# A change to a kernel

A Trainium2 kernel in Tile. Each change is traced through the code before it is run; then its result is given, and at the end why.

## The inputs

From the reference program:

~~~python
D_MODEL = 1024
BATCH = 1
SEQ = 1024
DEPTH = 1
CTX_LEN = 256
GRID_W = 64
D_MIX = D_MODEL
W_A = D_MIX // 4
W_B = D_MIX // 4
W_C = D_MIX // 4
W_D = D_MIX - W_A - W_B - W_C
MLSTM_HEADS = 4
MLSTM_HD = W_A // MLSTM_HEADS
MLSTM_CHUNK = 64
SGU_GROUPS = 4
SGU_GD = W_B // SGU_GROUPS
SGU_CHUNK = 128
CONV_WIDTH = 31
CONV_PAD = CONV_WIDTH // 2
S5_P = 16
S5_GROUPS = W_D // S5_P
S5_N = 64
D_FF = -(-8 * D_MODEL // (3 * 256)) * 256
ALPHA = (2 * DEPTH) ** 0.25
BETA = (8 * DEPTH) ** -0.25
LN_EPS = 1e-5
OFF_B = 4 * W_A + 4 * MLSTM_HEADS
OFF_C = OFF_B + 2 * W_B
OFF_D = OFF_C + 2 * W_C
P_IN = OFF_D + W_D
kernel_name = 'hybrid_parallel_mlstm_sgu_conv_s5_dit'
_first_inputs = setup_inputs
_narrow_inputs = setup_inputs
~~~

The reference program's inputs, by name, type and shape:

~~~text
x: float32 [1, 1024, 1024]
c: float32 [1, 1024]
ctx: float32 [1, 256, 1024]
c_ctx: float32 [1024]
w_mod: float32 [1, 1024, 6144]
b_mod: float32 [1, 6144]
w_in: float32 [1, 1024, 2320]
mlstm_gate_bias: float32 [1, 16]
mlstm_norm_w: float32 [1, 256]
sgu_ln_w: float32 [1, 256]
sgu_ln_b: float32 [1, 256]
sgu_w: float32 [1, 4, 128, 128]
sgu_b: float32 [1, 4, 128]
conv_w: float32 [1, 31, 256]
conv_b: float32 [1, 256]
conv_ln_w: float32 [1, 256]
conv_ln_b: float32 [1, 256]
s5_a_re: float32 [1, 2, 16, 64]
s5_a_im: float32 [1, 2, 16, 64]
s5_log_dt: float32 [1, 2, 16]
s5_b_re: float32 [1, 16, 64, 16]
s5_b_im: float32 [1, 16, 64, 16]
s5_c_re: float32 [1, 16, 16, 64]
s5_c_im: float32 [1, 16, 16, 64]
s5_d: float32 [1, 256]
s5_glu_w: float32 [1, 256, 256]
s5_glu_b: float32 [1, 256]
w_out: float32 [1, 1024, 1024]
ln1_w: float32 [1, 1024]
ln1_b: float32 [1, 1024]
w_ffn_in: float32 [1, 1024, 5632]
w_ffn_out: float32 [1, 2816, 1024]
ln2_w: float32 [1, 1024]
ln2_b: float32 [1, 1024]
~~~

## The kernel

This version passes the check below. Parts that the changes do not touch are left out, as marked.

~~~python
import itertools
import math
from contextlib import ExitStack
import numpy as np
import concourse.bass as bass
import concourse.tile as tile
from concourse import mybir
F32 = mybir.dt.float32
F32R = mybir.dt.float32r
I32 = mybir.dt.int32
AF = mybir.ActivationFunctionType
ALU = mybir.AluOpType
MUL, ADD, SUB, MAX, MIN = ALU.mult, ALU.add, ALU.subtract, ALU.max, ALU.min
MAGIC = 12582912.0
def bc(ap, shape):
    return ap.to_broadcast(shape)
class Env:
    pass
class Slices:
    def __init__(self, t):
        self.t, self.o = t, 0
    def __call__(self, shape, rows=128):
        n = 1
        for s in shape:
            n *= s
        x = self.t[0:rows, self.o:self.o + n]
        self.o += n
        assert self.o <= self.t.shape[1]
        if len(shape) == 2:
            x = x.rearrange("p (a b) -> p a b", b=shape[1])
        elif len(shape) == 3:
            x = x.rearrange("p (a b c) -> p a b c", b=shape[1], c=shape[2])
        return x
# ... lines 34 to 50 left out
def s5_pre(e, pool, tab):
    nc = e.nc
    v, a, pe = nc.vector, nc.scalar, nc.tensor
    S = Env()
    par = pool.tile([128, 568], F32, name="s5par")
# ... lines 56 to 59 left out
    cut, cut2 = (Slices(pool.tile([128, 1280], F32, name="s5U", tag="s5U", bufs=2)) for _ in range(2))
# ... lines 61 to 63 left out
    def t16(n, keep=False):
        return pool.tile(C16, F32, name=n) if keep else cut([16])
# ... lines 66 to 77 left out
    v.tensor_scalar(ph, ph, inv, None, op0=MUL)
    hi, lo = t16("s5hi"), t16("s5lo")
    v.tensor_scalar(hi, ph, 3072.0, 3072.0, op0=ADD, op1=SUB)
    v.tensor_tensor(lo, ph, hi, op=SUB)
    S.hi8, S.lo8 = t16("s5hi8", True), t16("s5lo8", True)
    f8 = t16("s5f8")
# ... lines 84 to 88 left out
    PS = [128, 16, 9]
# ... lines 90 to 95 left out
    v.tensor_tensor(f, f, n, op=SUB)
    v.tensor_tensor(n, lidx, bc(lo[:, :, None], PS), op=MUL)
    v.tensor_tensor(f, f, n, op=ADD)
    a.activation(s1, f, AF.Sin, scale=math.pi)
    a.activation(s2, f, AF.Sin, scale=math.pi / 2)
    S.pr, S.pi = pool.tile(PS, F32, name="s5pr"), pool.tile(PS, F32, name="s5pi")
# ... lines 102 to 128 left out
    S.Bb = pool.tile([128, 2, 2, 8, 16], F32, name="s5Bb")
    BS = [128, 8, 16]
    tb = pool.tile([128, 8, 16], F32, name="s5tb", tag="s5TT")
# ... lines 132 to 140 left out
    S.dd = pool.tile([32, 8, 16], F32, name="s5dd")
    v.tensor_tensor(S.dd, bc(dsk[:, :, None], [32, 8, 16]), bc(e.dl16[0:32, None, :], [32, 8, 16]), op=MUL)
    return S
NP = 2
def s5_unit_tables(e, S, u, tp, wp):
# ... lines 146 to 148 left out
    WT = tp.tile([128, NP, 2, 2, 128], F32, name="s5W", tag="s5W")
    V = tp.tile([128, 2, 2, NP, 9, 16], F32, name="s5V", bufs=2)
    WS = [128, NP, 8, 16]
    VS = [128, NP, 9, 16]
    for d in range(2):
        dp = slice(d * 8 + P0, d * 8 + P0 + NP)
        pr, pi = S.pr[:, dp, :], S.pi[:, dp, :]
        if d == 0:
            prw, piw = pr[:, :, 7::-1], pi[:, :, 7::-1]
        else:
            prw, piw = pr[:, :, 0:8], pi[:, :, 0:8]
        prw, piw = bc(prw[:, :, :, None], WS), bc(piw[:, :, :, None], WS)
        Br, Bi = (bc(S.Bb[:, d, i, P0:P0 + NP, None, :], WS) for i in range(2))
        wr, wi, t1 = (wp.tile(WS, F32, name=f"s5{x}", tag=f"s5{x}") for x in ("S0", "S1", "tc"))
# ... lines 163 to 166 left out
        t2 = wp.tile(WS, F32, name="s5tc", tag="s5tc")
# ... lines 168 to 180 left out
        t1, t2 = (wp.tile(VS, F32, name=f"s5t{x}", tag=f"s5t{x}") for x in "ab")
# ... lines 182 to 184 left out
        t1, t2 = (wp.tile(VS, F32, name=f"s5t{x}", tag=f"s5t{x}") for x in "ab")
# ... lines 186 to 189 left out
    BD = e.mx.tile([128, 4, NP, 32], F32, name="cxn", tag="cxn")
# ... lines 191 to 194 left out
    TT = wp.tile([32, NP, 15, 16], F32, name="s5TT", tag="s5TT")
    for pp in range(NP // 2):
        ps = e.ps("b")
        for x in range(2):
            P = pp * 2 + x
# ... lines 200 to 211 left out
    dr = e.dram.tile([32, NP, 240], F32, name="s5dr")
    e.dma(dr, TT.rearrange("p P l q -> p P (l q)"))
    M = tp.tile([128, NP, 2, 128], F32, name="s5M", tag="s5M", bufs=2)
# ... lines 215 to 218 left out
    Ec = tp.tile([128, 2, NP, 160], F32, name="s5Ec")
    Es = tp.tile([128, 2, NP, 2, 160], F32, name="s5Es")
    for d in range(2):
        f, n = Es[:, d, :, 1], wp.tile([128, NP, 160], F32, name="s5ta", tag="s5ta")
# ... lines 223 to 238 left out
    T = Env()
    T.WT, T.V, T.M, T.Ec, T.Es = WT, V, M, Ec, Es
    return T
def s5_unit(e, S, T, u, U, Yg, wp):
# ... lines 243 to 246 left out
    for P in range(NP):
        SS = []
        for d in range(2):
            dp = d * 8 + P0 + P
            ps = e.ps("b")
            X = ps[:, 0:320].rearrange("p (r c) -> p r c", r=2)
# ... lines 253 to 256 left out
            t1, t2, s = (wp.tile([128, 2, 160], F32, name=f"s5{x}", tag=f"s5{x}") for x in ("r1", "r2", "sc"))
            Ec, Es = T.Ec[:, d, P, None, :], T.Es[:, d, P]
            if d:
                X = X[:, :, ::-1]
# ... lines 261 to 267 left out
            SD = wp.tile([128, 2, 128], F32, name=f"s5S{d}", tag=f"s5S{d}")
            q1, q2 = (wp.tile([128, 2, 128], F32, name=f"s5{x}", tag=f"s5{x}") for x in ("r2", "sc"))
            v.tensor_tensor(q1, t1[:, :, w], bc(Ec[:, :, w], [128, 2, 128]), op=MUL)
            v.tensor_tensor(q2, t1[:, :, w], Es[:, :, w], op=MUL)
            v.tensor_tensor(SD if d == 0 else SD[:, :, ::-1], q1, q2[:, ::-1], op=SUB)
            SS.append(SD)
        for d in range(2):
# ... lines 275 to 287 left out
def s5_out(e, Yg, y0, yT, gw, gb, wp):
# ... lines 289 to 296 left out
    for m in range(2):
        for half in range(2):
# ... lines 299 to 302 left out
            sg = wp.tile([128, 512], F32, name="s5sg", tag="s5M", bufs=2)
            a.activation(sg, ps, AF.Sigmoid, bias=gb[:, m:m + 1])
            v.tensor_tensor(yT[:, m, half * 512:(half + 1) * 512], y0[m][:, half * 512:(half + 1) * 512], sg, op=MUL)
NEG = -1.0e30
HO = (0, 2, 1, 3)
def mlstm_consts():
# ... lines 309 to 312 left out
    for b in (0, 64):
        for h in range(4):
            for i in range(10):
                r = b + h * 10 + i
                sel1[r, i] = 1
                sel2[r, i * 4 + HO.index(h)] = 1
                dl[r, HO.index(h)] = 1
                if i == 0:
                    rst[:, r] = NEG
# ... lines 322 to 325 left out
def mlstm_gates(e, Gk, page, kp):
    nc = e.nc
    v, a, pe = nc.vector, nc.scalar, nc.tensor
    G = Env()
    N = 104
# ... lines 331 to 342 left out
    IF = cut([2, 128])
# ... lines 344 to 347 left out
    I, F = IF[0:N, 0], IF[0:N, 1]
# ... lines 349 to 382 left out
    G.dec = kp.tile([128, 2, 2, 10], F32, name="mdec")
# ... lines 384 to 389 left out
    Q = cut([3, 128])
    nc.gpsimd.memset(Q, 0.0)
    hl = kp.tile([128, 4, 128], F32R, name="mhl", tag="mD", bufs=3)
    hi, lo, nh, nl = (hl[0:N, i] for i in range(4))
    v.tensor_copy(hi, av)
    v.tensor_tensor(lo, av, hi.bitcast(F32), op=SUB)
    v.tensor_scalar(nh, A, -1.0, None, op0=MUL)
    v.scalar_tensor_tensor(nl, A, -1.0, nh.bitcast(F32), op0=MUL, op1=SUB)
    G.AL, G.R = [], []
    for d in range(2):
        q = slice(d * 64, d * 64 + 40)
        R = (lambda x: x) if d == 0 else (lambda x: x[:, ::-1])
# ... lines 402 to 404 left out
        AL = kp.tile([128, 128], F32R, name=f"mAL{d}")
        RR = kp.tile([128, 4, 128], F32R, name=f"mR{d}")
        nc.gpsimd.memset(AL.bitcast(F32), 0.0)
        nc.gpsimd.memset(RR.bitcast(F32), 0.0)
        for x, (s1, s2) in enumerate(((hi, nh), (lo, nl))):
            o = slice(x * 64, x * 64 + 40)
            v.tensor_copy(R(AL[o]), s1[q].bitcast(F32))
            src = s2[q].bitcast(F32)
            src = src if d == 0 else src[:, ::-1]
            v.tensor_tensor(RR[o], bc(src[:, None, :], [40, 4, 128]), bc(e.dl4[q, :, None], [40, 4, 128]), op=MUL)
        G.AL.append(AL)
# ... lines 416 to 419 left out
    G.TW = kp.tile([128, 3, 2, 40], F32, name="mTW")
    for d in range(2):
        pv = ps[:, 0:3 * N].rearrange("p (i n) -> p i n", i=3)[:, :, d * 64:d * 64 + 40]
        if d == 0:
            a.activation(G.TW[:, :, d], pv, AF.Exp)
        else:
            pv, tv = (x.rearrange("p i (h c) -> p i h c", h=4) for x in (pv, G.TW[:, :, d]))
            for i in range(3):
# ... lines 428 to 430 left out
def mlstm_states(e, G, kxc, vxc, kT, vx, C, wp):
    nc = e.nc
    v, a, pe = nc.vector, nc.scalar, nc.tensor
    C0 = wp.tile([128, 2, 2, 65], F32, name="mC0", tag="mC0")
    def delta(ps, d, i, k, vv):
        if d:
            i = 1 - i if i < 2 else 11 - i
        ke = wp.tile([128, 4, 64], F32, name="mke", tag="mtmp", bufs=2)
        v.tensor_tensor(ke, k.rearrange("p (h k) -> p h k", h=4),
                        bc(G.TW[:, 0, d].rearrange("p (h c) -> p h c", h=4)[:, :, i:i + 1], [128, 4, 64]), op=MUL)
        for h in range(4):
            hh = h % 2
            pe.matmul(ps[hh * 64:hh * 64 + 64, h // 2, d, :], lhsT=ke[:, h, :], rhs=vv[:, h, :], start=True, stop=True)
    def bank():
        return e.ps("b")[:, 0:260].rearrange("p (r d x) -> p r d x", r=2, d=2)
    def step(o, prev, d, i, add):
        for r in range(2):
            v.scalar_tensor_tensor(o[:, r], prev[:, r], G.dec[:, r, d, i:i + 1], add[:, r], op0=MUL, op1=ADD)
    for i in range(2):
        ps = bank()
        for d in range(2):
            j = i if d == 0 else 1 - i
            delta(ps, d, i, kxc[:, j], vxc[:, j])
            if i == 0:
                v.tensor_copy(C0[:, :, d], ps[:, :, d])
            else:
                step(C[:, 7 * d, :, d], C0[:, :, d], d, i, ps[:, :, d])
    for c in range(8):
# ... lines 459 to 472 left out
def mlstm_chunk(e, G, c, qT, kT, vx, hb, wp):
# ... lines 474 to 476 left out
    S = [e.ps("a") for _ in range(2)]
    for r in range(2):
        for hh in range(2):
            q = slice(hh * 64, hh * 64 + 64)
            pe.matmul(S[hh][:, r * 128:(r + 1) * 128], lhsT=kT[q, r, tk], rhs=qT[q, r, tk], start=True, stop=True)
    step = lambda d: 2 + c if d == 0 else 9 - c
    D = []
    for d in range(2):
# ... lines 485 to 492 left out
        D.append(wp.tile([128, 4, 128], F32, name="mD", tag="mD", bufs=3))
        a.activation(D[d].rearrange("p h t -> p (h t)"), ps, AF.Exp)
    for d in range(2):
        for hh in range(2):
            P = D[d][:, hh * 2:hh * 2 + 2]
            v.tensor_tensor(P, S[hh][:, 0:256].rearrange("p (r t) -> p r t", r=2), P, op=MUL)
    tmp = wp.tile([128, 2, 4, 65], F32, name="mtmp", tag="mtmp", bufs=2)
    I = [e.ps("a") for _ in range(2)]
# ... lines 501 to 514 left out
    r = wp.tile([128, 2, 2, 2], F32, name="mr")
# ... lines 516 to 520 left out
    t2 = wp.tile([128, 8, 64], F32, name="mt2", tag="mD", bufs=3)
# ... lines 522 to 524 left out
def mlstm_norm(e, hb, sq, c0, nw, sig, yT, wp, NC=4):
    nc = e.nc
    v, a, pe = nc.vector, nc.scalar, nc.tensor
    K = NC * 4
    X = hb.rearrange("p c h d -> p (c h) d")
    mu = wp.tile([128, K], F32, name="mmu")
# ... lines 531 to 545 left out
def sgu_consts(e, lnb, bsb, wsT, B):
    v, a, pe = e.nc.vector, e.nc.scalar, e.nc.tensor
    ps = e.ps("c")
    for g in range(4):
        pe.matmul(ps[(g % 2) * 64:(g % 2) * 64 + 64, (g // 2) * 128:(g // 2 + 1) * 128],
                  lhsT=bc(e.one, [128, 64]), rhs=wsT[:, g, :], start=True, stop=True)
    for j in range(2):
        v.scalar_tensor_tensor(B[:, j], ps[:, j * 128:(j + 1) * 128], lnb[:, j:j + 1], bsb[:, j], op0=MUL, op1=ADD)
def ln_stats(e, srcs, wp, tag, n):
    v = e.nc.vector
    st = wp.tile([128, len(srcs), 6], F32, name=f"{tag}st")
    mv = wp.tile([128, len(srcs), 2], F32, name=f"{tag}mv")
    for i, s in enumerate(srcs):
        v.bn_stats(st[:, i], s)
        v.bn_aggr(mv[:, i], st[:, i])
    e.nc.scalar.activation(mv[:, :, 1], mv[:, :, 1], AF.Sqrt, bias=e.eps)
    v.reciprocal(mv[:, :, 1], mv[:, :, 1])
    v.scalar_tensor_tensor(mv[:, :, 0], mv[:, :, 0], -1.0, mv[:, :, 1], op0=MUL, op1=MUL)
    return mv
def sgu_norm(e, gv, c0, wp):
    mv = ln_stats(e, [gv[:, c0 + i] for i in range(4)], wp, "g", 256)
    for i in range(4):
        g = gv[:, c0 + i]
        e.nc.scalar.activation(g, g, AF.Identity, scale=mv[:, i, 1:2], bias=mv[:, i, 0:1])
def sgu_mix(e, vn, h, wsT, B, lnw, yT, wp):
    v, pe = e.nc.vector, e.nc.tensor
    for j in range(2):
# ... lines 573 to 578 left out
        t = wp.tile([128, 4, 128], F32, name="gwl", tag="gwl")
# ... lines 580 to 583 left out
def conv_sums(e, wc, ws):
    v = e.nc.vector
    v.tensor_tensor(ws[:, :, 0:15], wc[:, :, 0:30:2], wc[:, :, 1:31:2], op=ADD)
    v.tensor_copy(ws[:, :, 15], wc[:, :, 30])
def conv_taps(e, ap, j, wc, ws, bcol, p0, p1):
# ... lines 589 to 599 left out
    for k in range(16):
        o = xo[:, :, 0:32] if k == 15 else p1
        v.scalar_tensor_tensor(o, xo[:, :, k:k + 32], ws[:, j, k:k + 1], p1, op0=MUL, op1=ADD if k else SUB)
def conv_norm(e, x, y, q, lnw, lnb, wp):
    v, a, pe = e.nc.vector, e.nc.scalar, e.nc.tensor
# ... lines 605 to 611 left out
    xn = wp.tile([128, 2, 256], F32, name="cxn")
# ... lines 613 to 621 left out
D = 1024
DFF = 2816
NFF = DFF // 128
ALPHA = 2.0 ** 0.25
PASSES = ((0, 0), (0, 1), (1, 0))
CST = (("ident", 128), ("jrow", 160), ("dl16", 16), ("dl4", 4), ("rst", 104),
       ("sel1", 10), ("sel2", 40), ("maskf", 128), ("maskb", 128))
VEC = (("b1", "b_mod", 0, 16), ("b2", "b_mod", 16, 24), ("mnw", "mlstm_norm_w", 0, 2), ("glw", "sgu_ln_w", 0, 2),
       ("glb", "sgu_ln_b", 0, 2), ("cb", "conv_b", 0, 2), ("clw", "conv_ln_w", 0, 2), ("clb", "conv_ln_b", 0, 2),
       ("gb", "s5_glu_b", 0, 2), ("l1w", "ln1_w", 0, 8), ("l1b", "ln1_b", 0, 8))
TCOLS = tuple((n, c + b * 128) for n, c, nb in (("q", 0, 2), ("k", 256, 2), ("o", 768, 2), ("u", 1040, 2), ("ca", 1552, 2),
                                                ("cg", 1808, 2), ("d", 2064, 2)) for b in range(nb))
def layout(x):
# ... lines 635 to 638 left out
    g["cols"] = f(np.concatenate([kp(x["c"]), kp(x["c_ctx"])] + [kp(x[src][0])[:, k0:k0 + nk] for _, src, k0, nk in VEC]
                               + [np.tile(np.eye(32, 2, dtype=np.float32), (4, 1))], 1))
# ... lines 641 to 660 left out
    g["wo"] = f(x["w_out"][0].reshape(4, 2, 128, 2, 512).transpose(3, 0, 2, 1, 4))
    g["w2"] = f(x["w_ffn_out"][0].reshape(NFF // 2, 2, 128, 2, 512).transpose(1, 3, 2, 0, 4).reshape(4, 128, NFF // 2, 512))
    g["w2k"] = f(x["w_ffn_out"][0].reshape(NFF // 2, 2, 128, 2, 512).transpose(0, 2, 1, 3, 4).reshape(NFF // 2, 128, 4, 512))
    return g
def const_table():
    c = mlstm_consts()
    c["ident"] = np.eye(128, dtype=np.float32)
    c["jrow"] = np.tile(np.arange(160, dtype=np.float32), (128, 1))
    c["dl16"] = np.tile(np.eye(16, dtype=np.float32), (8, 1))
    return np.ascontiguousarray(np.concatenate([c[n] for n, _ in CST], 1))
ORDER = """ctx_v ctx_k conv_in.0 conv_in.1 conv_w val gates key states query chunk.0 chunk.3 chunk.2 sgu_v mod.0 chunk.1 sgu_w out_gate mod.1
norm.0 mod.2 chunk.4 norm.2 taps.1 sgu_u gate1 sgu.0 taps.0 conv_n.0 conv_n.1 chunk.5 chunk.6 chunk.7 sgu.1 norm.6 conv_n.2
conv_n.3 norm.4"""
def body(tc, A, out):
# ... lines 675 to 679 left out
    with st:
        cp = st.enter_context(tc.tile_pool(name="const", bufs=1))
        pg = st.enter_context(tc.tile_pool(name="pages", bufs=9))
        sg = st.enter_context(tc.tile_pool(name="stage", bufs=2))
        pp = st.enter_context(tc.tile_pool(name="psum", bufs=1, space=bass.MemoryType.PSUM))
        e.dram = st.enter_context(tc.tile_pool(name="dram", bufs=2, space=bass.MemoryType.DRAM))
        banks = {"mm": 3, "a": 2, "b": 2, "c": 1}
        e.ps = lambda tag: pp.tile([128, 512], F32, name=tag, tag=tag, bufs=banks[tag])
        ps_mm = lambda: e.ps("mm")
        page = lambda shape, dt=F32: pg.tile(shape, dt, name="pg", tag="pg")
        e.tmp = lambda shape, n: sg.tile(shape, F32, name=n, tag=n)
        ld = nc.sync.dma_start
        def e_dma(o, i, slow=False):
            if slow:
                return gp.dma_start(o, i, allow_slow_non_contiguous=True)
            return nc.sync.dma_start(o, i)
        e.dma = e_dma
        cols = cp.tile([128, 88], F32, name="cols")
        ld(cols, A["cols"])
        cst = cp.tile([128, sum(n for _, n in CST)], F32, name="cst")
# ... lines 700 to 704 left out
        oz = cp.tile([128, 3], F32, name="oz")
# ... lines 706 to 709 left out
        ccol = cp.tile([128, 16], F32, name="ccol")
# ... lines 711 to 717 left out
        mx = tc.alloc_tile_pool(name="mx", bufs=1, side="right")
        e.mx = mx
        s5 = tc.alloc_tile_pool(name="s5", bufs=1)
        modc = s5.tile([128, 16, 2], F32, name="modc")
        mc = modc.rearrange("p (a j) s -> p a j s", a=2)
        b1 = col["b1"].rearrange("p (a j) -> p a j", a=2)
        def wload(src, nk, width):
            raw = sg.tile([128, nk, width], F32, name="raw", tag="raw")
            ld(raw, src)
            return raw
        def quarter_slot(shape, dt):
            return sg.tile(shape, dt, name="whl", tag="whl", bufs=4)
        def split2(hi, lo, r):
            with tc.high_priority():
                a.copy(hi, r)
                v.tensor_tensor(lo, r, hi.bitcast(F32), op=SUB)
        def wsplit(raw, scale=None, pool_tag=None):
            nk, width = raw.shape[1:]
            if scale is not None:
                gp.tensor_tensor(raw, raw, scale, op=MUL)
            n = nk if pool_tag else nk // 2
            hls = []
            for k in range(0, nk, n):
                hl = (pool_tag or quarter_slot)([128, 2, n, width], F32R)
                split2(hl[:, 0], hl[:, 1], raw[:, k:k + n])
                hls.append(hl)
            return lambda wi, k: hls[k // n][:, wi, k % n]
        def wtile(src, nk, width, **kw_):
            return wsplit(wload(src, nk, width), **kw_)
# ... lines 747 to 749 left out
        def projT(W, halves, rhs, cps=None, mm=None, ks=range(8), acc=None, first=True, last=True):
            ps, cpt = acc or ({h: (mm or ps_mm)() for h in halves}, e.ps("a") if cps else None)
            for i, k in enumerate(ks):
                for n, (wi, hi) in enumerate(PASSES):
                    f = dict(start=(first and i == 0 and n == 0), stop=(last and i == len(ks) - 1 and n == 2))
                    for h in halves:
                        pe.matmul(ps[h], lhsT=W(wi, k), rhs=rhs(hi, h, k), **f)
                    if cps:
                        pe.matmul(cpt[:, 0:256], lhsT=W(wi, k), rhs=cps(hi, k), **f)
            return ps, cpt
        def projK(Ws, lhs, ps):
            for k in range(8):
                for n, (wi, hi) in enumerate(PASSES):
                    pe.matmul(ps, lhsT=lhs(hi, k), rhs=Ws[k // 4](wi, k % 4),
                              start=(k == 0 and n == 0), stop=(k == 7 and n == 2))
        hc = [page([128, 8, 256], F32R), mx.tile([128, 8, 256], F32R, name="yd", tag="yd")]
        H = [[None] * 4 for _ in range(2)]
        Hr = lambda hl, h, k: H[hl][k // 2][:, k % 2, h * 512:(h + 1) * 512]
        hcr = lambda hl, k: hc[hl][:, k]
        c32 = s5.tile([128, 8, 32], F32, name="c32", tag="s5M", bufs=2)
        v.memset(c32, 0.0)
        a.activation(c32[:, :, 0:2], cols[:, 0:16].rearrange("p (s k) -> p k s", s=2), AF.Silu)
        xs = mx.tile([128, 3, D], F32, name="xt", tag="ap")
        cx, ws, Wd = {}, {}, []
        def arrive(k):
            if k % 3 == 2:
                ws[k] = [s5.tile([128, 4, 256], F32, name="s5W", tag="s5W"), s5.tile([128, 4, 256], F32, name="s5V", bufs=2)]
            else:
                w = mx.tile([128, 8, 256], F32, name="vx", tag="vx") if k % 3 else s5.tile([128, 8, 256], F32, name="s5Yg", tag="s5Yg")
# ... lines 779 to 787 left out
            cx[k] = s5.tile([128, 256], F32, name=n, tag=n)
# ... lines 789 to 792 left out
        def mods(k):
            pm = e.ps("b")
            for n in range(2):
                for g in range(4):
                    pe.matmul(pm[g * 32:(g + 1) * 32, 0:256], lhsT=c32[:, n * 4 + g, :], rhs=ws[k][n][:, g],
                              start=(n == 0), stop=(n == 1))
            mrow[k] = e.tmp([128, 512], "hs")
            a.copy(mrow[k][:, 0:256], pm[:, 0:256])
        def modulate(k):
# ... lines 802 to 806 left out
            if k % 2 == 0:
                for hl in range(2):
                    H[hl][k // 2] = page([128, 2, D], F32R)
            for s_, x, hi, lo in ((0, xs[:, k % 3], H[0][k // 2][:, k % 2], H[1][k // 2][:, k % 2]),
                                  (1, cx[k], hc[0][:, k], hc[1][:, k])):
                a.activation(x, x, AF.Identity, scale=modc[:, 8 + k, s_:s_ + 1], bias=modc[:, k, s_:s_ + 1])
                a.copy(hi, x)
                v.tensor_tensor(lo, x, hi.bitcast(F32), op=SUB)
        acc = [(dict(enumerate(e.ps(t) for t in tags)), e.ps(c)) for tags, c in ((("mm", "mm"), "a"), (("mm", "a"), "c"))]
        zero = e.tmp([128, 512], "hs")
        gp.memset(zero, 0.0)
        pw = e.ps("b")
        def warm(n):
            for _ in range(n):
                pe.matmul(pw, lhsT=zero[:, 0:128], rhs=zero, start=True, stop=True)
        def products(b, k):
            projT(Wd[b], (0, 1), Hr, hcr, ks=(k,), acc=acc[b], first=(k == 0), last=(k == 7))
        with tc.manual_schedule():
            for k in range(3):
                arrive(k)
# ... lines 827 to 847 left out
        S = s5_pre(e, s5, A["s5p"])
# ... lines 849 to 852 left out
        kxc = mx.tile([128, 2, 256], F32, name="kxc", tag="kxc")
        vxc = mx.tile([128, 2, 4, 65], F32, name="vxc", tag="vxc")
        Gk = cp.tile([128, 10, 16], F32, name="Gk")
        gbias = cp.tile([128, 16], F32, name="gbias")
        gp.dma_start(gbias, A["mlstm_gate_bias"].to_broadcast([128, 16]))
        wvg = lambda: [wtile(A["wv"][kh], 4, 272) for kh in range(2)]
        def evac_vg(ps, vdst, j):
            a.copy(vdst[:, :, 0:64], ps[:, 0:256].rearrange("p (h x) -> p h x", h=4))
            gp_ones(vdst)
            v.tensor_tensor(Gk[:, j], ps[:, 256:272], gbias, op=ADD)
        def gp_ones(vdst):
            gp.memset(vdst[:, :, 64:65], 1.0)
        def mod_acc(acc, wt, c0):
            n = acc.shape[-1]
            for k in range(8):
                w = wt()
                ld(w, wm[k * 128:(k + 1) * 128, c0:c0 + n])
                if k:
                    v.scalar_tensor_tensor(acc, w, ccol[:, k:k + 1], acc, op0=MUL, op1=ADD)
                else:
                    v.tensor_scalar(acc, w, ccol[:, k:k + 1], None, op0=MUL)
        m2c = cp.tile([128, 24], F32, name="m2c")
        def mod_late(groups, acc_, wt, tag):
            for i in groups:
                acc = acc_()
                mod_acc(acc, wt, (4 + i) * 512)
                ps = e.ps(tag)
                for j in range(4):
                    pe.matmul(ps[:, j:j + 1], lhsT=acc[:, j * 128:(j + 1) * 128], rhs=e.one, start=True, stop=True)
                v.tensor_tensor(m2c[:, i * 4:i * 4 + 4], ps[:, 0:4], col["b2"][:, i * 4:i * 4 + 4], op=ADD)
        U = []
        zd = e.dram.tile([2, 128, 8, 192], F32, name="zd")
        for b in range(2):
            zs = s5.tile([128, 8, 160], F32, name="s5zs", tag=("s5Yg", "s5V")[b], bufs=b + 1)
# ... lines 887 to 892 left out
            Ub = s5.tile([128, 8, 192], F32, name="s5U", bufs=2)
# ... lines 894 to 897 left out
        Yg = s5.tile([128, 8, 256], F32, name="s5Yg", tag="s5Yg")
        NU = 8 // NP
        T = T0
        for u in range(NU):
            s5_unit(e, S, T, u, Ug, Yg, s5)
            if u < NU - 1:
                T = s5_unit_tables(e, S, u + 1, s5, s5)
        gw = s5.tile([128, 2, 256], F32, name="s5gw", tag="s5TT")
        gp.dma_start(gw, A["s5_glu_w"][0].rearrange("(k p) m -> p k m", p=128))
        y["d"] = mx.tile([128, 2, 1024], F32, name="yd", tag="yd")
        s5_out(e, Yg, [s5.tile([128, 1024], F32, name="s5U", bufs=2) for _ in range(2)], y["d"], gw, col["gb"], s5)
        s5.release()
        step = {}
        def do(f):
            step[f.__name__] = f
            return f
        X = Env()
        @do
        def ctx_k():
            Wk = [wtile(A["wk"][kh], 4, 256) for kh in range(2)]
            for j in range(2):
                ps = ps_mm()
                projK(Wk, ctxl(j), ps[:, 0:256])
                a.activation(kxc[:, j], ps[:, 0:256], AF.Copy, scale=0.125)
        @do
        def ctx_v():
            Wv = wvg()
            for j in range(2):
                ps = ps_mm()
                projK(Wv, ctxl(j), ps[:, 0:272])
                evac_vg(ps, vxc[:, j], j)
        ap = mx.tile([128, 2, 16, 96], F32, name="ap", tag="ap")
        gp.memset(ap, 0.0)
        y["c"] = ap.rearrange("p j r t -> p j (r t)")[:, :, 0:D]
        def conv_in(j):
            ps, _ = projT(wtile(wT["ca"][j], 8, 128), (0, 1), Hr)
            for h in range(2):
                a.copy(ap[:, j, h * 8:h * 8 + 8, 15:79], ps[h].rearrange("p (r t) -> p r t", t=64))
            ps, _ = projT(wtile(wT["cg"][j], 8, 128), (0, 1), Hr)
            for h in range(2):
                th = e.tmp([128, 512], "hs").rearrange("p (r t) -> p r t", t=64)
                w_ = ap[:, j, h * 8:h * 8 + 8, 15:79]
                with tc.high_priority():
                    a.activation(th, ps[h].rearrange("p (r t) -> p r t", t=64), AF.Tanh, scale=0.5)
                    v.scalar_tensor_tensor(w_, th, 1.0, w_, op0=ADD, op1=MUL)
        @do
        def conv_w():
            X.wc = mx.tile([128, 2, 31], F32, name="wc")
            gp.dma_start(X.wc, A["conv_t"])
            tc.keep_in_program_order(v.tensor_scalar(X.wc, X.wc, 0.5, None, op0=MUL))
            X.wcs = mx.tile([128, 2, 16], F32, name="wcs")
            conv_sums(e, X.wc, X.wcs)
        @do
        def val():
            X.vx = mx.tile([128, 8, 4, 65], F32, name="vx", tag="vx")
            Wv = wvg()
            for j in range(8):
                ps = ps_mm()
                projK(Wv, lat(j), ps[:, 0:272])
                evac_vg(ps, X.vx[:, j], 2 + j)
        def latT(o, name, func, **kw_):
            for b in range(2):
                ps, _ = projT(wtile(wT[name][b], 8, 128), (0, 1), Hr)
                for h in range(2):
                    a.activation(o[:, b, h * 512:(h + 1) * 512], ps[h], func, **kw_)
            return o
        pg2 = st.enter_context(tc.tile_pool(name="pages2", bufs=4, reuse_waits="tile"))
        page2 = lambda shape, dt=F32: pg2.tile(shape, dt, name="pg2", tag="pg2")
        mp = tc.alloc_tile_pool(name="mixers", bufs=1, side="right", reuse_waits="tile")
        @do
        def gates():
            cr = mp.tile([128, 434], F32R, name="cr")
            v.tensor_copy(cr[:, 0:128], e.ident)
            v.tensor_copy(cr[:, 128:434], cst[:, off["sel1"].start:off["maskb"].stop])
            e.identr, e.sel1, e.sel2 = cr[:, 0:128], cr[:, 128:138], cr[:, 138:178]
            e.mask = cr[:, 178:434].rearrange("p (d t) -> p d t", d=2)
            X.G = mlstm_gates(e, Gk, mp.tile([128, 2080], F32, name="mC", tag="mC"), mp)
        @do
        def key():
            X.kT = latT(page([128, 2, 1024]), "k", AF.Copy, scale=0.125)
        @do
        def states():
            C = mp.tile([128, 8, 2, 2, 65], F32, name="mC", tag="mC")
            mlstm_states(e, X.G, kxc, vxc, X.kT, X.vx, C, mp)
            X.hb = C.rearrange("p c r d x -> p c (r d) x")[:, :, :, 0:64]
        @do
        def query():
            X.qT = latT(page2([128, 2, 1024]), "q", AF.Copy)
        @do
        def out_gate():
            y["a"] = latT(page2([128, 2, 1024]), "o", AF.Sigmoid)
        def chunk(c):
            mlstm_chunk(e, X.G, c, X.qT, X.kT, X.vx[:, c], X.hb[:, c], mp)
        def norm(c):
            mlstm_norm(e, X.hb[:, c:c + 2], mp.tile([128, 8, 64], F32, name="msq", tag="mD", bufs=3), c, col["mnw"],
                       y["a"], y["a"], mp, NC=2)
        mq = iter(range(99))
        def mod(i):
            mod_late(range(i, i + 1), lambda: mx.tile([128, 512], F32, name="macc", tag="kxc"),
                     lambda: mx.tile([128, 512], F32, name="mw", tag=("vxc", "mw")[next(mq) % 2]), "c")
        @do
        def sgu_u():
            y["b"] = latT(page2([128, 2, 1024]), "u", AF.Gelu_apprx_tanh)
        @do
        def sgu_v():
            X.gv = page2([128, 8, 256])
            Wb = [wtile(A["wb"][kh], 4, 256) for kh in range(2)]
            for j2 in range(4):
                ps = ps_mm()
                for i in range(2):
                    projK(Wb, lat(j2 * 2 + i), ps[:, i * 256:(i + 1) * 256])
                a.activation(X.gv[:, j2 * 2:j2 * 2 + 2].rearrange("p i x -> p (i x)"), ps, AF.Gelu_apprx_tanh)
        @do
        def gate1():
            g1d = page([128, 2, D])
            X.g1 = g1d[:, 1]
            for i in range(8):
                v.tensor_scalar(g1d[:, 0, i * 128:(i + 1) * 128], e.ident, m2c[:, i:i + 1], None, op0=MUL)
            for c in range(2):
                cs_ = slice(c * 512, (c + 1) * 512)
                ps = ps_mm()
                pe.matmul(ps, lhsT=bc(e.one, [128, 128]), rhs=g1d[:, 0, cs_], start=True, stop=True)
                a.copy(X.g1[:, cs_], ps)
        @do
        def sgu_w():
            X.wsT, X.B = mp.tile([128, 4, 128], F32, name="gw"), mp.tile([128, 2, 128], F32, name="gbs", tag="mC0")
            gp.dma_start(X.wsT, A["sgu_wt"])
            gp.dma_start(X.B, A["sgu_bb"])
            sgu_consts(e, col["glb"], X.B, X.wsT, X.B)
        def sgu_half(hf):
            sgu_norm(e, X.gv, hf * 4, mp)
            sgu_mix(e, X.gv, hf, X.wsT, X.B, col["glw"], y["b"], mp)
        def taps(j):
            conv_taps(e, ap[:, j], j, X.wc, X.wcs, col["cb"], mx.tile([128, 16, 33], F32, name="cp0"),
                      mx.tile([128, 16, 32], F32, name="cxn", tag="cxn"))
        def conv_n(q):
            conv_norm(e, ap, y["c"], q, col["clw"], col["clb"], mx)
        def run(order):
            for n in order.split():
                if n in step:
                    step[n]()
                else:
                    f, i = n.rsplit(".", 1)
                    dict(conv_in=conv_in, chunk=chunk, norm=norm, mod=mod, sgu=sgu_half, taps=taps, conv_n=conv_n)[f](int(i))
        run(ORDER)
        sh2, sc2 = (m2c[:, i * 8:(i + 1) * 8] for i in (1, 2))
        s2, b2 = (cp.tile([128, 8], F32, name=n) for n in ("s2", "b2"))
        lns = cp.tile([128, 8, 14], F32, name="Gk", tag="Gk")
        def stats(t):
            st6, mv = lns[:, t, 0:12], lns[:, t, 12:14]
            v.bn_aggr(mv, st6)
            v.tensor_scalar(mv[:, 1:2], mv[:, 1:2], 1e-5, None, op0=ADD)
            a.activation(mv[:, 1:2], mv[:, 1:2], AF.Sqrt)
            v.reciprocal(mv[:, 1:2], mv[:, 1:2])
            return mv
        def layer_norm(r, t, dst):
            mv = stats(t)
            v.tensor_scalar(mv[:, 0:1], mv[:, 0:1], mv[:, 1:2], -1.0, op0=MUL, op1=MUL)
            a.activation(dst, r, AF.Identity, scale=mv[:, 1:2], bias=mv[:, 0:1])
        XN = []
        H2 = [[[None, None], [None, None]] for _ in range(2)]
        Yr = lambda hl, h, k: Y[hl][h][k // 4][:, k % 4]
        H2r = lambda hl, h, k: H2[hl][h][k // 4][:, k % 4]
        Y = [[[None, None], [None, None]] for _ in range(2)]
        KORD = (6, 7, 2, 3, 4, 5, 0, 1)
        def out_proj(half):
            for kk in (1, 0):
                for hl in range(2):
                    Y[hl][half][kk] = page([128, 4, 512], F32R)
                for n, i0 in ((("d", 2), ("c", 0)) if kk else (("b", 2), ("a", 0))):
                    src = y[n][:, :, half * 512:(half + 1) * 512]
                    hi, lo = (Y[hl][half][kk][:, i0:i0 + 2] for hl in range(2))
                    a.copy(hi, src)
                    v.tensor_tensor(lo, src, hi.bitcast(F32), op=SUB)
            for i in range(2):
                XN.append((page, page2)[half]([128, 2, D]))
                ld(XN[-1], A["x"][0, half * 512 + i * 256:half * 512 + (i + 1) * 256].rearrange("(i p) d -> p i d", p=128))
            for c in range(2):
                cs_ = slice(c * 512, (c + 1) * 512)
                Ws = {kk: wtile(A["wo"][c, kk], 2, 512, pool_tag=tag) for kk, tag in ((3, None), (1, None), (2, page), (0, page))}
                for t in range(4):
                    ps = ps_mm()
                    for i, k in enumerate(KORD):
                        for n, (wi, hi) in enumerate(PASSES):
                            pe.matmul(ps, lhsT=Yr(hi, half, k)[:, t * 128:(t + 1) * 128], rhs=Ws[k // 2](wi, k % 2),
                                      start=(i + n == 0), stop=(i == 7 and n == 2))
                    x_ = XN[half * 2 + t // 2][:, t % 2, cs_]
                    t_ = e.tmp([128, 512], "hs")
                    v.tensor_tensor(t_, ps, X.g1[:, cs_], op=MUL)
                    v.scalar_tensor_tensor(x_, x_, ALPHA, t_, op0=MUL, op1=ADD)
        def ln1(half, new):
            for t in range(half * 4, half * 4 + 4):
                xn = XN[t // 2][:, t % 2]
                for c in range(2):
                    v.bn_stats(lns[:, t, c * 6:c * 6 + 6], xn[:, c * 512:(c + 1) * 512])
                layer_norm(xn, t, xn)
            for k in range(8):
                if k % 4 == 0:
                    for hl in range(2):
                        H2[hl][half][k // 4] = new[k // 4]([128, 4, 512], F32R)
                ps = e.ps("ab"[k % 2])
                for i in range(4):
                    tt = half * 4 + i
                    pe.transpose(ps[:, i * 128:(i + 1) * 128], XN[tt // 2][:, tt % 2, k * 128:(k + 1) * 128], e.ident)
                hi, lo = (H2[hl][half][k // 4][:, k % 4] for hl in range(2))
                t_ = e.tmp([128, 512], "hs")
                a.activation(hi, ps, AF.Identity, scale=s2[:, k:k + 1], bias=b2[:, k:k + 1])
                a.activation(t_, ps, AF.Identity, scale=s2[:, k:k + 1], bias=b2[:, k:k + 1])
                v.tensor_tensor(lo, t_, hi.bitcast(F32), op=SUB)
        out_proj(0)
        mw = mx.tile([128, 4, 512], F32, name="vx", tag="vx")
        ms = iter(range(32))
        ma = iter(("kxc", "vxc") * 2)
        mod_late(range(3, 6), lambda: mx.tile([128, 512], F32, name="macc", tag=next(ma)), lambda: mw[:, next(ms) % 4], "c")
        v.scalar_tensor_tensor(s2, sc2, 1.0, col["l1w"], op0=ADD, op1=MUL)
        v.scalar_tensor_tensor(b2, sc2, 1.0, col["l1b"], op0=ADD, op1=MUL)
        v.tensor_tensor(b2, b2, sh2, op=ADD)
        out_proj(1)
        ln1(0, (page, page2))
        mp.release()
        mx.release()
        pg3 = st.enter_context(tc.tile_pool(name="pages3", bufs=8, side="right", reuse_waits="tile"))
        page3 = lambda shape, dt=F32: pg3.tile(shape, dt, name="pg3", tag="pg3")
        def residual(half, buf):
            ab = buf([128, 2, D])
            ld(ab[:, 0], A["ln1_w"].to_broadcast([128, D]))
            ld(ab[:, 1], A["ln1_b"].to_broadcast([128, D]))
            for t in range(half * 2, half * 2 + 2):
                for i in range(2):
                    x = XN[t][:, i]
                    v.scalar_tensor_tensor(x, x, ALPHA, ab[:, 0], op0=MUL, op1=MUL)
                    v.scalar_tensor_tensor(x, ab[:, 1], ALPHA, x, op0=MUL, op1=ADD)
        ln1(1, (page3, page3))
        residual(0, page)
        g2 = pg3.tile([128, D], F32, name="g2", tag="g2", bufs=1)
        wk = [None]
        def wpage():
            if wk[0] is None:
                wk[0] = page3([128, 2, D])
                return wk[0][:, 0]
            w, wk[0] = wk[0][:, 1], None
            return w
        mod_acc(g2, wpage, 5 * D)
        brow = page3([1, D])
        ld(brow, A["b_mod"][:, 5 * D:6 * D])
        v.tensor_tensor(g2[0:1], g2[0:1], brow, op=ADD)
        pss = [e.ps("a") for _ in range(2)]
        for j in range(2):
            pe.matmul(pss[j], lhsT=bc(e.one, [128, 128]), rhs=g2[:, j * 512:(j + 1) * 512], start=True, stop=True)
        for j in range(2):
            a.copy(g2[:, j * 512:(j + 1) * 512], pss[j])
        def gate_up(i, Wg, Wu, s, halves):
            pg_, _ = projT(Wg, halves, H2r)
            for h in halves:
                a.activation(s[:, i, h], pg_[h], AF.Silu)
            pu, _ = projT(Wu, halves, H2r, mm=lambda: e.ps("b"))
            for h in halves:
                v.tensor_tensor(s[:, i, h], pu[h], s[:, i, h], op=MUL)
        def gate_up_w(f, **kw_):
            return [wtile(A["w1"][o + f], 8, 128, **kw_) for o in (0, NFF)]
        quarter = lambda h, k: [H2[hl][h][k] for hl in range(2)]
        def b_sums():
            B = {"11": quarter(0, 0), "21": quarter(0, 1), "22": quarter(1, 1)}
            B12 = quarter(1, 0)
            def less(r, x, y=None):
                v.tensor_tensor(r, x[0].bitcast(F32), y[0].bitcast(F32) if y else r, op=SUB)
                v.tensor_tensor(r, r, x[1].bitcast(F32), op=ADD)
                if y:
                    v.tensor_tensor(r, r, y[1].bitcast(F32), op=SUB)
            def parts(r, tag):
                x = [tag([128, 4, 512], F32R) for _ in range(2)]
                a.copy(x[0], r)
                v.tensor_tensor(x[1], r, x[0].bitcast(F32), op=SUB)
                return x
            r = page([128, 4, 512])
            less(r, B["22"], B12)
            B["T3"] = parts(r, page3)
            yield B
            r = page([128, 4, 512])
            less(r, B12, B["11"])
            B["T1"] = parts(r, page3)
            yield
            less(r, B["22"])
            B["T2"] = parts(r, page3)
            less(r, B["21"])
            yield
            B["T4"] = parts(r, page)
            yield
        def a_sums(f):
            r0, r1 = (wload(A["w1"][f + i], 8, 128) for i in range(2))
            lo, hi = slice(0, 4), slice(4, 8)
            def parts(r):
                x = quarter_slot([128, 2, 4, 128], F32R)
                split2(x[:, 0], x[:, 1], r)
                return x
            yield parts(r0[:, lo])
            v.tensor_tensor(r1[:, lo], r1[:, lo], r1[:, hi], op=ADD)
            v.tensor_tensor(r0[:, lo], r1[:, lo], r0[:, lo], op=SUB)
            yield parts(r0[:, lo])
            yield parts(r0[:, hi])
            yield parts(r1[:, lo])
            v.tensor_tensor(r1[:, lo], r1[:, hi], r0[:, lo], op=SUB)
            yield parts(r1[:, lo])
            v.tensor_tensor(r0[:, hi], r0[:, hi], r0[:, lo], op=SUB)
            yield parts(r0[:, hi])
            yield parts(r1[:, hi])
        def strassen(f, B, out, spare, use):
            Ws = list(a_sums(f))
            def product(b, ps, first=True):
                W = Ws.pop(0)
                for k in range(4):
                    for n, (wi, hi) in enumerate(PASSES):
                        pe.matmul(ps, lhsT=W[:, wi, k, :], rhs=B[b][hi][:, k], start=(first and k + n == 0), stop=(k == 3 and n == 2),
                                  skip_group_check=True)
            def add(o, x, ps):
                with tc.high_priority():
                    v.tensor_tensor(o, x, ps, op=ADD)
            X, Y = e.ps("mm"), e.ps("a")
            product("11", X)
            u2 = e.tmp([128, 512], "hs")
            with tc.high_priority():
                a.copy(u2, X)
            product("T2", Y)
            add(u2, u2, Y)
            product("21", X, False)
            use(0, 0, X)
            Z = e.ps("b")
            product("T1", Z)
            vv = e.tmp([128, 512], "hs")
            add(vv, u2, Z)
            W_ = e.ps("mm")
            product("T3", W_)
            o = out(1, 1, None)
            add(o, vv, W_)
            use(1, 1, o)
            Q = e.ps("a")
            product("22", Q)
            o = out(0, 1, vv)
            add(o, vv, Q)
            use(0, 1, o)
            product("T4", W_, False)
            o = out(1, 0, u2)
            add(o, u2, W_)
            use(1, 0, o)
        def gate_up2(f, B, s, between):
            def gate(i, h, c):
                a.activation(s[:, i, h], c, AF.Silu)
            def up(i, h, c):
                v.tensor_tensor(s[:, i, h], c, s[:, i, h], op=MUL)
            def slot(i, h, spare):
                return pg3.tile([128, 512], F32, name="c12", tag="c12", bufs=1) if spare is None else spare
            strassen(f, B, lambda i, h, spare: s[:, i, h], None, gate)
            between()
            strassen(NFF + f, B, slot, None, up)
        gd = e.dram.tile([8, 128, NFF // 2, 512], F32, name="gd", bufs=1)
        td = e.dram.tile([4, 128, NFF // 2, 512], F32, name="td", bufs=1)
        def w2_sums(k):
            X = page([128, 4, 512])
            ld(X, A["w2k"][k])
            v.tensor_tensor(X[:, 3], X[:, 3], X[:, 1], op=SUB)
            v.tensor_tensor(X[:, 1], X[:, 1], X[:, 0], op=SUB)
            v.tensor_tensor(X[:, 0], X[:, 3], X[:, 0], op=ADD)
            v.tensor_tensor(X[:, 2], X[:, 2], X[:, 0], op=SUB)
            ld(td[:, :, k].rearrange("m p c -> p m c"), X)
        def spill(f, s):
            k = f // 2
            S = page([128, 4, 512])
            v.tensor_tensor(S[:, 0], s[:, 0, 1], s[:, 1, 1], op=ADD)
            v.tensor_tensor(S[:, 1], s[:, 0, 0], s[:, 0, 1], op=SUB)
            v.tensor_tensor(S[:, 2], S[:, 0], s[:, 0, 0], op=SUB)
            v.tensor_tensor(S[:, 3], s[:, 1, 0], S[:, 2], op=SUB)
            ld(gd[0:4, :, k].rearrange("m p c -> p m c"), s.rearrange("p i h c -> p (i h) c"))
            ld(gd[4:8, :, k].rearrange("m p c -> p m c"), S)
        pair = lambda: page([128, 2, 2, 512])
        Ws = [gate_up_w(0), gate_up_w(1, pool_tag=page)]
        s = pair()
        for h in range(2):
            for i in range(2):
                gate_up(i, *Ws[i], s, (h,))
        residual(1, page3)
        sums = b_sums()
        B = next(sums)
        spill(0, s)
        s = pair()
        for i in range(2):
            gate_up(i, *gate_up_w(2 + i), s, (0, 1))
            next(sums)
        spill(2, s)
        next(sums)
        for f in range(4, NFF, 2):
            s = pair()
            gate_up2(f, B, s, lambda: [w2_sums(k) for k in ((f // 2 - 2,) if f < NFF - 4 else (f // 2 - 2, f // 2))])
            spill(f, s)
        NK = NFF // 2
        ring = itertools.cycle((page, page3, page, page3, page3))
        def weights(b, k, n):
            r = sg.tile([128, n, 512], F32, name="raw", tag="raw")
            src = td[("T2", "T1", "T4", "T3").index(b)] if b[0] == "T" else A["w2"][("11", "12", "21", "22").index(b)]
            ld(r, src[:, k:k + n])
            return r
        def operands(m, b, k, n):
            get = next(ring)
            out_ = []
            x = sg.tile([128, n, 512], F32, name="whl", tag="whl", bufs=4)
            ld(x, gd[m, :, k:k + n])
            for r in (x, weights(b, k, n)):
                hl = get([128, 2, n, 512], F32R)
                split2(hl[:, 0], hl[:, 1], r)
                out_.append(hl)
            return out_
        CH = [(k, min(2, NK - k)) for k in range(0, NK, 2)]
        def mms(ps, ops, k0, n, ts, first):
            Ag, Bg = ops
            for k in range(n):
                for m, (wi, hi) in enumerate(PASSES):
                    for t in ts:
                        pe.matmul(ps[t], lhsT=Ag[:, hi, k, t * 128:(t + 1) * 128], rhs=Bg[:, wi, k],
                                  start=(first and k0 + k + m == 0), stop=(k0 + k == NK - 1 and m == 2), skip_group_check=True)
        def product2(m, b, ps, first=True):
            for k, n in CH:
                mms(ps, operands(m, b, k, n), k, n, range(4), first)
        P = lambda: [e.ps(t) for t in ("mm", "mm", "mm", "c")]
        Q = lambda: [e.ps(t) for t in ("a", "a", "b", "b")]
        col_ = [slice(c * 512, (c + 1) * 512) for c in range(2)]
        row = lambda t: XN[t // 2][:, t % 2]
        stat = cp.tile([128, 8, 4], F32, name="Gk", tag="Gk")
        def scaled(z, x, c):
            v.tensor_tensor(z, x, g2[:, col_[c]], op=MUL)
            return z
        def gather(t, c, ps):
            with tc.high_priority():
                r = row(t)[:, col_[c]]
                v.scalar_tensor_tensor(r, r, 1.0, scaled(e.tmp([128, 512], "hs"), ps, c), op0=MUL, op1=ADD, accum_out=stat[:, t, c:c + 1])
        def add_row(t, c, z):
            r = row(t)[:, col_[c]]
            v.tensor_tensor(r, r, z, op=ADD)
        def ln2(t, last=False):
            r = row(t)
            mean, rstd = stat[:, t, 2:3], stat[:, t, 3:4]
            v.tensor_scalar(mean, stat[:, t, 0:1], stat[:, t, 1:2], -1.0 / D, op0=ADD, op1=MUL)
            a.activation(sq[:, t % 2], r, AF.Square, bias=mean, accum_out=rstd)
            v.tensor_scalar(rstd, rstd, 1.0 / D, 1e-5, op0=MUL, op1=ADD)
            a.activation(rstd, rstd, AF.Sqrt)
            v.reciprocal(rstd, rstd)
            for cs_ in (slice(0, 512), slice(512, D)) if last else (slice(0, D),):
                v.scalar_tensor_tensor(r[:, cs_], r[:, cs_], mean, l2[:, 0, cs_], op0=ADD, op1=MUL)
                v.scalar_tensor_tensor(r[:, cs_], r[:, cs_], rstd, l2[:, 1, cs_], op0=MUL, op1=ADD)
                ld(out[0, t * 128:(t + 1) * 128, cs_], r[:, cs_])
        p, q = P(), Q()
        product2(0, "11", p)
        x1 = page2([128, 4, 512])
        for t in range(4):
            a.copy(x1[:, t], p[t])
        product2(6, "T2", q)
        u2 = page2([128, 4, 512])
        for t in range(4):
            v.tensor_tensor(u2[:, t], x1[:, t], q[t], op=ADD)
            add_row(4 + t, 0, scaled(x1[:, t], u2[:, t], 0))
        product2(2, "21", p, False)
        for t in range(4):
            gather(t, 0, p[t])
        q = Q()
        product2(4, "T1", q)
        for t in range(4):
            v.tensor_tensor(u2[:, t], u2[:, t], q[t], op=ADD)
            z = scaled(x1[:, t], u2[:, t], 1)
            add_row(t, 1, z)
            add_row(4 + t, 1, z)
        p = P()
        product2(7, "22", p)
        l2, sq = page([128, 2, D]), page2([128, 2, D])
        ld(l2[:, 0], A["ln2_w"].to_broadcast([128, D]))
        ld(l2[:, 1], A["ln2_b"].to_broadcast([128, D]))
        for t in range(4):
            gather(t, 1, p[t])
            ln2(t)
        q = Q()
        product2(5, "T3", q)
        for t in range(4):
            gather(4 + t, 1, q[t])
        O = [operands(3, "T4", k, n) for k, n in CH]
        for (k, n), o in list(zip(CH, O))[:2]:
            mms(q, o, k, n, range(4), False)
        for t in range(4):
            for (k, n), o in list(zip(CH, O))[2:]:
                mms(q, o, k, n, (t,), False)
            gather(4 + t, 0, q[t])
            ln2(4 + t, t == 3)
_OUTS = [((1, 1024, 1024), 'float32')]
def kernel(**inputs):
    import concourse.bacc as _bacc
    from concourse.bass_utils import run_bass_kernel_spmd as _run
    nc = _bacc.Bacc("TRN2", target_bir_lowering=False, num_devices=1)
    arrays, aps = {}, {}
    given = layout(inputs)
    for name, x in given.items():
        arrays[f"in_{name}_dram"] = x
        aps[name] = nc.dram_tensor(f"in_{name}_dram", x.shape, mybir.dt.from_np(x.dtype), kind="ExternalInput").ap()
    shape, dtype = _OUTS[0]
    out = nc.dram_tensor("out_0_dram", shape, mybir.dt.from_np(np.dtype(dtype)), kind="ExternalOutput").ap()
    with tile.TileContext(nc) as tc:
        body(tc, aps, out)
    r = _run(nc, [arrays], core_ids=[0])
    return r.results[0]["out_0_dram"]
~~~

## The check

Each version is built for the chip and then run in the instruction-level simulator with its race detector on. The run must end, and the outputs must be finite and agree with the reference within bounds. A version can fail by a data race, a semaphore race, a deadlock, NaN or inf, wrong values, a read of memory that it has not written, or a refusal by the build. The simulator fills memory that was never written with NaN and refuses most reads of bytes that still belong to an earlier tile. Tile gives a tile its slot at its first write; tiles of one tag take their slots in the order in which the code first writes them, while other ready work may be reordered; a deadlock over slots is found when the kernel is built.

## Change 1, to the kernel above

~~~diff
--- before.py
+++ after.py
@@ -1191,17 +1191,20 @@
                 split2(x[:, 0], x[:, 1], r)
                 return x
             yield parts(r0[:, lo])
-            v.tensor_tensor(r1[:, lo], r1[:, lo], r1[:, hi], op=ADD)
-            v.tensor_tensor(r0[:, lo], r1[:, lo], r0[:, lo], op=SUB)
+            with tc.high_priority():
+                v.tensor_tensor(r1[:, lo], r1[:, lo], r1[:, hi], op=ADD)
+                v.tensor_tensor(r0[:, lo], r1[:, lo], r0[:, lo], op=SUB)
             yield parts(r0[:, lo])
             yield parts(r0[:, hi])
             yield parts(r1[:, lo])
-            v.tensor_tensor(r1[:, lo], r1[:, hi], r0[:, lo], op=SUB)
+            with tc.high_priority():
+                v.tensor_tensor(r1[:, lo], r1[:, hi], r0[:, lo], op=SUB)
             yield parts(r1[:, lo])
-            v.tensor_tensor(r0[:, hi], r0[:, hi], r0[:, lo], op=SUB)
+            with tc.high_priority():
+                v.tensor_tensor(r0[:, hi], r0[:, hi], r0[:, lo], op=SUB)
             yield parts(r0[:, hi])
             yield parts(r1[:, hi])
-        def strassen(f, B, out, spare, use):
+        def strassen(f, B, out, use, inner=None):
             Ws = list(a_sums(f))
             def product(b, ps, first=True):
                 W = Ws.pop(0)
@@ -1217,6 +1220,8 @@
             u2 = e.tmp([128, 512], "hs")
             with tc.high_priority():
                 a.copy(u2, X)
+            if inner:
+                inner()
             product("T2", Y)
             add(u2, u2, Y)
             product("21", X, False)
@@ -1239,16 +1244,15 @@
             o = out(1, 0, u2)
             add(o, u2, W_)
             use(1, 0, o)
-        def gate_up2(f, B, s, between):
+        def gate_up2(f, B, s, *inner):
             def gate(i, h, c):
                 a.activation(s[:, i, h], c, AF.Silu)
             def up(i, h, c):
                 v.tensor_tensor(s[:, i, h], c, s[:, i, h], op=MUL)
             def slot(i, h, spare):
                 return pg3.tile([128, 512], F32, name="c12", tag="c12", bufs=1) if spare is None else spare
-            strassen(f, B, lambda i, h, spare: s[:, i, h], None, gate)
-            between()
-            strassen(NFF + f, B, slot, None, up)
+            strassen(f, B, lambda i, h, spare: s[:, i, h], gate, inner[0])
+            strassen(NFF + f, B, slot, up, inner[1])
         gd = e.dram.tile([8, 128, NFF // 2, 512], F32, name="gd", bufs=1)
         td = e.dram.tile([4, 128, NFF // 2, 512], F32, name="td", bufs=1)
         def w2_sums(k):
@@ -1286,7 +1290,8 @@
         next(sums)
         for f in range(4, NFF, 2):
             s = pair()
-            gate_up2(f, B, s, lambda: [w2_sums(k) for k in ((f // 2 - 2,) if f < NFF - 4 else (f // 2 - 2, f // 2))])
+            k = f // 2 - 2
+            gate_up2(f, B, s, (lambda: w2_sums(NFF // 2 - 2 + (f > 8))) if f in (8, 14) else None, lambda: w2_sums(k))
             spill(f, s)
         NK = NFF // 2
         ring = itertools.cycle((page, page3, page, page3, page3))
~~~

### Trace

1. The hunks, in order.
- Hunk 1a: four in-place `v.tensor_tensor` sums on `r0`, `r1` (tag "raw", 2 slots) in `a_sums` go under `tc.high_priority()`. Operands are unchanged.
- Hunk 1b: `strassen` loses the parameter `spare` and gains `inner=None`.
- Hunk 2: `inner()` is called after `a.copy(u2, X)` and before `product("T2", Y)`. Live at that point, among others: PSUM `X` ("mm"), `u2` ("hs"), and the "whl" tiles of `Ws`.
- Hunk 3: `gate_up2` takes `*inner`; `between()` goes; the gate call gets `inner[0]` and the up call gets `inner[1]`.
- Hunk 4: a new schedule of `w2_sums` calls. It touches tag "pg" (9 slots), DRAM `td` and `A["w2k"]`, and adds a name `k` in `body`.

2. Signatures. `strassen(f, B, out, use, inner=None)` is called as `strassen(f, B, lambda ..., gate, inner[0])` and `strassen(NFF + f, B, slot, up, inner[1])`, so the positions match. Was the removed `spare` used in the body of `strassen`? It appears only as a parameter of `slot` and of the lambda, which receive `None`, `vv` or `u2` through `out(...)`. The loop passes two values after `s`, so both `inner[0]` and `inner[1]` exist, and `if inner:` skips a `None`.

3. Coverage of `td`. `NFF = 2816 // 128 = 22`, so `td` has 11 k-slices, 0 to 10, and `f` runs 4, 6, ..., 20.
- Before: `f // 2 - 2` gave 0 to 8, and for f >= 18 also `f // 2`, which gave 9 and 10.
- After, `inner[1]`: f=4 gives k=0, f=6 gives 1, f=12 gives 4, f=20 gives 8.
- After, `inner[0]`: f=8 gives `11 - 2 + False` = 9, and f=14 gives `9 + True` = 10.

Does `NFF // 2 - 2 + (f > 8)` yield 9 as the base? `22 // 2 - 2` = 9, so it does. All eleven slices are written once each, and the highest index, `A["w2k"][10]`, lies inside the leading dimension of 11. The readers, `ld(r, src[:, k:k + n])` in `weights` with `CH` covering 0 to 10, are traced after the loop and find every slice written.

4. Late binding. Could the lambdas see a later `f` or `k`? Both are called inside `gate_up2` within the same trip, before the loop advances. Could `k` be rebound before the call? `for k in range(4)` in `product` is local to `product`, and `k = f // 2` in `spill` is local to `spill`; `w2_sums(k)` has its own parameter. Later uses such as `CH = [(k, ...) for k in ...]` and `for (k, n), o in ...` bind `k` afresh. The closure therefore reads the value set on the line above it.

5. What `w2_sums` touches. It writes `X = page([128, 4, 512])` by `ld(X, A["w2k"][k])`, makes four DVE subtractions and additions in place, then stores with `ld(td[:, :, k]..., X)`. Its `X` is a local name and does not shadow the PSUM `X` of `strassen`, which `product("21", X, False)` still accumulates into. It uses no PSUM and no matmul, so the written-bits of the `X` bank, left open between product "11" and product "21", are untouched. The operands are fp32 SBUF on DVE and plain DMA on the sync queue, all legal.

6. Slots of "pg" during the loop. Long-lived tiles: `XN[0]` and `XN[1]` (2), `H2[hl][0][0]`, which is `B["11"]` (2), and `B["T4"]` (2), so 6. The tile `r` of `b_sums` and `Ws[1]` are dead by f=4. That leaves 3 slots for `s`, the `X` of `w2_sums` and the `S` of `spill`.
- Trip f=4: `s` is first written at `use(0, 0, X)` of the gate call; `X(0)` comes in the up call; `S` comes in `spill`. The peak is 6 + 3 = 9.
- Trip f=8: `X(9)` is now first written before `s(8)`, although `pair()` is called first. The write order is `s(6)`, `X(1)`, `S(6)`, `X(9)`, `s(8)`, `X(2)`, `S(8)`.

Can `X(9)` wait on something that waits on it? It needs one of `s(6)`, `X(1)`, `S(6)` released. Their last readers are the stores in `spill(6)` and `w2_sums(1)`, all earlier in program order. `s(8)` takes the next freed slot. `X(2)` needs a slot while only `s(8)` is held long, and `X(9)` is released by its own store, which depends on the four DVE ops alone. Trip f=14 repeats the pattern with `X(10)`, and f=20 has one `X` where it formerly had two. At no trip are more than 9 tiles needed together.

7. Neighbours on DVE and the sync queue. `Ws = list(a_sums(f))` traces seven `parts` into 4 "whl" slots, so parts 5, 6 and 7 need the products "11", "T2" and "21" to finish. The DVE work of `w2_sums` is now traced between product "11" and product "T2". Is there a cycle through the in-order DVE queue? The `w2_sums` ops wait only for their load, and the load waits for a "pg" slot freed by earlier work (step 6). Product "T2" needs part 2, which is among the first four and needs no slot from later work. On the sync queue, the load of `X` follows the two `wload` calls of the same `strassen`. The store to `td` waits for DVE ops that need nothing from later loads. The next `wload` pair waits for the "raw" slots, released by `parts(r0[:, hi])` and `parts(r1[:, hi])`, which depend on products that need no `td` store.

8. The raised priority. Can `v.tensor_tensor(r0[:, lo], r1[:, lo], r0[:, lo], op=SUB)` overtake the reads of `r0[:, lo]` in the preceding `parts`? It overwrites what `a.copy(hi, r)` and `v.tensor_tensor(lo, r, ...)` read, and Tile tracks that write-after-read on the tile; priority chooses only among ready instructions. The same holds for the write to `r1[:, lo]` after part 4 and the write to `r0[:, hi]` after part 3. None of the four allocates a tile, so the first-write order of "whl" and "raw" stays as coded, and the arithmetic is identical.

9. The removed `between()` carried no wait of its own, only the `w2_sums` calls counted in step 3. No pool, `bufs` count or shape grows, so SBUF and PSUM totals stay the same. The partly omitted functions lie before this region and none of them decides the matter.

10. Weighing. No fault was followed to a failure: indices cover 0 to 10, the closures bind correctly, and values are unchanged. The riskiest new access is `ld(X, A["w2k"][k])` at f=8 and f=14, which claims a "pg" slot ahead of `s`. It is closed by the stores in `spill(f, s)` of the previous trip, `ld(gd[0:4, :, k]...)` and `ld(gd[4:8, :, k]...)`, which free slots without depending on the new call. A slot deadlock from the altered schedule is the remaining possibility, and no cycle was found. The version is expected to pass.

Verdict before the run: it passes the check (chance of passing: 88 in 100).

### Result

The version passed the check. It also gave the right result on a Trainium2 chip.

## Why change 1 passed

A near version produced NaN or inf:

~~~text
NonfiniteError: td_4992 has 65536 nan elements, 100%
~~~

From that version to this one:

~~~diff
--- before.py
+++ after.py
@@ -1205,5 +1205,5 @@
             yield parts(r0[:, hi])
             yield parts(r1[:, hi])
-        def strassen(f, B, out, spare, use):
+        def strassen(f, B, out, use, inner=None):
             Ws = list(a_sums(f))
             def product(b, ps, first=True):
@@ -1221,4 +1221,6 @@
             with tc.high_priority():
                 a.copy(u2, X)
+            if inner:
+                inner()
             product("T2", Y)
             add(u2, u2, Y)
@@ -1243,5 +1245,5 @@
             add(o, u2, W_)
             use(1, 0, o)
-        def gate_up2(f, B, s, between):
+        def gate_up2(f, B, s, *inner):
             def gate(i, h, c):
                 a.activation(s[:, i, h], c, AF.Silu)
@@ -1250,7 +1252,6 @@
             def slot(i, h, spare):
                 return pg3.tile([128, 512], F32, name="c12", tag="c12", bufs=1) if spare is None else spare
-            strassen(f, B, lambda i, h, spare: s[:, i, h], None, gate)
-            between()
-            strassen(NFF + f, B, slot, None, up)
+            strassen(f, B, lambda i, h, spare: s[:, i, h], gate, inner[0])
+            strassen(NFF + f, B, slot, up, inner[1])
         gd = e.dram.tile([8, 128, NFF // 2, 512], F32, name="gd", bufs=1)
         td = e.dram.tile([4, 128, NFF // 2, 512], F32, name="td", bufs=1)
@@ -1290,8 +1291,7 @@
         for f in range(4, NFF, 2):
             s = pair()
-            gate_up2(f, B, s, lambda: w2_sums(f // 2 - 2))
+            k = f // 2 - 2
+            gate_up2(f, B, s, (lambda: w2_sums(NFF // 2 - 2 + (f > 8))) if f in (8, 14) else None, lambda: w2_sums(k))
             spill(f, s)
-            if f in (6, 6):
-                w2_sums((6, 6).index(f) + NFF // 2 - 2)
         NK = NFF // 2
         ring = itertools.cycle((page, page3, page, page3, page3))
@@ -1304,5 +1304,5 @@
             get = next(ring)
             out_ = []
-            x = page3([128, n, 512]) if (m, k) == (0, 0) else sg.tile([128, n, 512], F32, name="whl", tag="whl", bufs=4)
+            x = sg.tile([128, n, 512], F32, name="whl", tag="whl", bufs=4)
             ld(x, gd[m, :, k:k + n])
             for r in (x, weights(b, k, n)):
@@ -1320,5 +1320,5 @@
                                   start=(first and k0 + k + m == 0), stop=(k0 + k == NK - 1 and m == 2), skip_group_check=True)
         def product2(m, b, ps, first=True):
-            for k, n in [(0, 1)] + [(k, 2) for k in range(1, NK, 2)] if m == 0 else CH:
+            for k, n in CH:
                 mms(ps, operands(m, b, k, n), k, n, range(4), first)
         P = lambda: [e.ps(t) for t in ("mm", "mm", "mm", "c")]
~~~

The place most open to breakage is the coverage of `td`, which has `NFF // 2` = 11 slices, each written only by the store in `w2_sums(k)`. The rule comes from the code and the check: `weights` reads every slice through `ld(r, src[:, k:k + n])`, and unwritten memory holds NaN.

The line that keeps it right is the new `gate_up2` call. `lambda: w2_sums(k)` gives 0 to 8 for f = 4 to 20. `w2_sums(NFF // 2 - 2 + (f > 8))` gives 9 at f = 8 and 10 at f = 14.

The near version wrote 0 to 8 the same way, then called `w2_sums((6, 6).index(f) + NFF // 2 - 2)` under `if f in (6, 6)`. That runs once, at f = 6, with index 0, so slice 9 is written and slice 10 never is. The message, `td_4992 has 65536 nan elements, 100%`, fits: 128 × 1 × 512 = 65536, the size of the last chunk of `CH`, (10, 1). The message names no slice, so slice 10 is inferred, likely in the "T2" product, the first traced reader of `td`. On a chip that load would likely return whatever the DRAM held (not run).

The trace in hindsight. The forecast was right. Step 3 decided it: slices 0 to 8 from `inner[1]`, 9 and 10 from `inner[0]`, the count the near version missed. Step 4 supports it, since each lambda runs within its own trip.

Step 6 holds: `s` is first written at `use(0, 0, X)` of the gate call, and the count 6 + 3 = 9 recomputes. One clause of step 1 is false: hunk 4 does not add the name `k` to `body`, which already binds it in `for k in range(3): arrive(k)`. The hunk rebinds it, and this does not change the result. Step 6 rested partly on left-out lines, which could hold further "pg" tiles. The successful build settles the slot deadlock left open in step 10, and the chip run confirms the values.

To carry over. When calls that fill a DRAM scratch tile slice by slice are moved to other trips of a loop, list the index each trip produces and compare the list with every slice the later loads read.
